# Two-layer forward pass: S5, delta-rule, gated linear attention, pooling, FFN

A Trainium2 kernel in Tile, and a series of changes to it. Each change is traced through the code, then its result is given.

Weights stream in by DMA on the sync queue, are split into high and low halves by ScalarE and VectorE, and feed `gemm`, which sums three products per block into a `pt` bank of PSUM. The normalised input `hs` takes one of the two slots of every tag `h0` to `h15` in pool `hp` and stays there until the last `gate` has read it; the other slots serve scratch tiles, `ys` and gate outputs. The generators `s5`, `dn_gates` and `dn_pair` are advanced by `pump` between gemms, so their VectorE, ScalarE and small matmul work lies among the large matmuls and uses the `side` banks. Results are merged through `br`, `ys`, `ydn` and the gates, and two FFNs, a gated linear attention and pooling block and a third FFN follow. Tile derives all semaphores from tile accesses and gives a slot to a new tile only when one of its tag's slots is free.

## The kernel

This version passes the check below. Parts that the changes do not touch are left out, as marked.

~~~python
import math
from contextlib import ExitStack
import numpy as np
import concourse.bass as bass
import concourse.tile as tile
from concourse import mybir
from concourse._compat import with_exitstack
F32 = mybir.dt.float32
F32R = mybir.dt.float32r
I32 = mybir.dt.int32
AF = mybir.ActivationFunctionType
ALU = mybir.AluOpType
PSUM = bass.MemoryType.PSUM
P = 128
T = 256
D = 2048
KT = D // P
EPS = 1e-6
HEADS = 8
FT = 44
NS = 32
PC = {}
_n = 0
for _name, _w in (
    ("mix_norm", 16), ("ffn_norm", 16), ("final_norm", 16), ("ffn1_norm", 16), ("mix_norm_2", 16),
    ("ffn2_norm", 16), ("final_norm_2", 16), ("s5_d", 8), ("dn_conv", 96), ("ffn_conv", 264),
    ("dn_norm", 1), ("pool_scale", 8), ("b_alpha", 4), ("gla_norm", 2), ("s5_re", 32), ("s5_im", 32),
    ("log_dt", 32), ("a_log", 8), ("dt_bias", 8),
):
    PC[_name] = (_n, _w)
    _n += _w
NPC = _n
CC = {}
_n = 0
for _name, _w in (("utri", P), ("lowmask", P), ("lev", 7 * P), ("lev0t", P)):
    CC[_name] = (_n, _w)
    _n += _w
NCC = _n
NC1 = P
@with_exitstack
def tile_kernel(ctx: ExitStack, tc: tile.TileContext, A, out, cfg=None):
    nc = tc.nc
    act, dve, pe, pool_e, sp = nc.scalar, nc.vector, nc.tensor, nc.gpsimd, nc.sync
    cfg = cfg or {}
    stop = cfg.get("stop")
    const = ctx.enter_context(tc.tile_pool(name="const", bufs=1))
    wp = ctx.enter_context(tc.tile_pool(name="wp", bufs=3))
    hp = ctx.enter_context(tc.tile_pool(name="hp", bufs=2))
    xp = ctx.enter_context(tc.tile_pool(name="xp", bufs=1))
    ev = ctx.enter_context(tc.tile_pool(name="ev", bufs=2))
    pg = ctx.enter_context(tc.tile_pool(name="pg", bufs=4, space=PSUM))
    px = ctx.enter_context(tc.tile_pool(name="px", bufs=4, space=PSUM))
    def bank():
        return px.tile([P, 512], F32, tag="side", name="side")
    def v3(ap, b):
        return ap.rearrange("p (a b) -> p a b", b=b)
    prm = const.tile([P, NPC], F32, name="prm")
    def quarter(q, name, keep=None):
        t = xp.tile([P, 4, T], F32, tag=f"x{q}", name=f"{name}{q}")
        if keep is not None:
            keep.append(t)
        return [t[:, i, :] for i in range(4)]
    def load_w(src, n=1024):
        raw = wp.tile([P, n], F32, tag="wr", bufs=cfg.get("wr", 4), name="wr")
        sp.dma_start(out=raw, in_=src)
        return raw
    x0, xq0 = [], []
    for q in range(4):
        t = xp.tile([P, 4, T], F32, tag=f"x{q}", name=f"x{q}")
# ... lines 70 to 75 left out
    def par(name, i=0, n=1):
        o, _ = PC[name]
        return prm[:, o + i : o + i + n]
    ones_mean = const.tile([P, P], F32, name="ones_mean")
    pool_e.memset(ones_mean, 1.0 / D)
    ones = const.tile([P, P], F32, name="ones")
    pool_e.memset(ones, 1.0)
    epst = const.tile([P, 2], F32, name="epst")
    pool_e.memset(epst[:, 0:1], EPS)
    pool_e.memset(epst[:, 1:2], EPS * EPS * P)
    warm = const.tile([P, 2], F32, name="warm")
    def warm_sqrt():
        act.activation(warm, epst, AF.Sqrt)
    warm_sqrt()
    ident = const.tile([P, P], F32, name="ident")
    sp.dma_start(out=ident, in_=A["ident"])
    def split_w(src, n=1024):
        raw = load_w(src, n)
        hi = wp.tile([P, n], F32R, tag="wh", bufs=cfg.get("wh", 3), name="wh")
        lo = wp.tile([P, n], F32R, tag="wl", bufs=cfg.get("wl", 3), name="wl")
        with tc.high_priority(offset=cfg.get("hpo", 600)):
            act.copy(out=hi, in_=raw)
            dve.tensor_tensor(out=lo, in0=raw, in1=hi.bitcast(F32), op=ALU.subtract)
        return hi, lo
    def split_x(dst, src):
        act.copy(out=dst[:, 0, :], in_=src)
        dve.tensor_tensor(out=dst[:, 1, :], in0=src, in1=dst[:, 0, :].bitcast(F32), op=ALU.subtract)
    def mm3(ps, wh, wl, xt, first, last):
        pe.matmul(ps, wl, xt[:, 0, :], start=first, stop=False)
        pe.matmul(ps, wh, xt[:, 1, :], start=False, stop=False)
        pe.matmul(ps, wh, xt[:, 0, :], start=False, stop=last)
    def gemm(srcs, xts):
        ps = pg.tile([P, T], F32, tag="pt", name="pt")
        n = len(xts)
        k = 0
        for s in srcs:
            hi, lo = split_w(s)
            h3, l3 = v3(hi, P), v3(lo, P)
            for j in range(8):
                mm3(ps, h3[:, j, :], l3[:, j, :], xts[k], k == 0, k == n - 1)
                k += 1
        return ps
    def gemm2(srcs, xts):
        ps = pg.tile([P, 2, T], F32, tag="pt", name="pt2")
        n = len(xts)
        k = 0
        for s in srcs:
            hi, lo = s if isinstance(s, tuple) else [v3(a, P) for a in split_w(s)]
            for j in range(min(8, n - k)):
                pe.matmul(ps.rearrange("p a b -> p (a b)"), hi[:, j, :], xts[k].rearrange("p a b -> p (a b)"),
                          start=k == 0, stop=False, skip_group_check=True)
                pe.matmul(ps[:, 0, :], lo[:, j, :], xts[k][:, 0, :], start=False, stop=k == n - 1,
                          skip_group_check=True)
                k += 1
        return ps
    def low_half(ps, scale=1.0):
        t = ev.tile([P, T], F32, tag="e0", bufs=3, name="lowh")
        act.activation(t, ps[:, 1, :], AF.Copy, scale=scale)
        return t
    def join(o, ps):
        add(o, ps[:, 0, :], low_half(ps))
    def gemm_f32(raws, xs):
        ps = pg.tile([P, T], F32, tag="pt", name="pt")
        for i, raw in enumerate(raws):
            r3 = v3(raw, P)
            for j in range(8):
                k = 8 * i + j
                pe.matmul(ps, r3[:, j, :], xs[k], start=k == 0, stop=k == len(xs) - 1)
        return ps
    def rsqrt(r, s, t):
        act.activation(r, s, AF.Sqrt)
        dve.reciprocal(out=r, in_=r)
        mul(t, s, r)
        mul(t, t, r)
        ts(t, t, -0.5, ALU.mult, 1.5, ALU.add)
        mul(r, r, t)
    def rstd_of(acc, pre=None, ps=None):
        if ps is None:
            ps = bank()
            pe.matmul(ps[:, :T], ones_mean, acc, start=True, stop=True)
        r = ev.tile([P, T], F32, tag="rstd", bufs=2, name="rstd")
        a = ev.tile([P, T], F32, tag="e0", bufs=3, name="ra")
        b = ev.tile([P, T], F32, tag="e1", bufs=3, name="rb")
# ... lines 159 to 166 left out
    def square(k, xk, acc):
        if k == 0:
            act.activation(acc, xk, AF.Square)
        else:
            sq = ev.tile([P, T], F32, tag="sq", name="sq")
            act.activation(sq, xk, AF.Square)
            dve.tensor_tensor(out=acc, in0=acc, in1=sq, op=ALU.add)
    def rstd_tok(acc, pre=None, sb=True):
        ps = bank()
        for t in range(2):
            pe.matmul(ps[:, t : t + 1], acc[:, P * t : P * t + P], ones_mean[:, 0:1], start=True, stop=True)
        c = ev2.tile([P, 4, 2], F32, tag="rc", bufs=2, name="rc")
        s_, r, t_, o = (c[:, i, :] for i in range(4))
# ... lines 180 to 189 left out
        rd = ev2.tile([P, 2, P], F32, tag="rdg", bufs=1, name="rdg")
# ... lines 191 to 196 left out
        b = ev.tile([P, T], F32, tag="rstd", bufs=2, name="rstd")
# ... lines 198 to 200 left out
        def __init__(self):
            self.acc = None
        def add(self, k, xk):
            if k == 0:
                self.acc = new_acc()
            square(k, xk, self.acc)
            if k == KT - 2:
                act.activation(warm, self.acc[:, 0:2], AF.Sqrt)
        def rstd(self):
            return rstd_tok(self.acc)[0]
    def norm_block(k, xk, gain):
        g = par(gain, k)
        h = hp.tile([P, 2, T], F32R, tag=f"h{k}", name=f"h{k}")
        act.activation(h[:, 0, :], xk, AF.Copy, scale=g)
        dve.scalar_tensor_tensor(out=h[:, 1, :], in0=xk, scalar=g, in1=h[:, 0, :].bitcast(F32),
                                 op0=ALU.mult, op1=ALU.subtract)
        return h
    def new_acc():
        return ev2.tile([P, T], F32, tag="acc", bufs=2, name="acc")
    def scratch(i, shape, name):
        return hp.tile(shape, F32, tag=f"h{8 + i}", name=name)
    lanes = [[], []]
    side = lanes[0]
    credit = [0.0]
    def pump(n):
        credit[0] += n
        while credit[0] >= 1.0:
            credit[0] -= 1.0
            for lane in lanes:
                while lane:
                    try:
                        next(lane[0])
                        break
                    except StopIteration:
                        lane.pop(0)
    def drain():
        while any(lanes):
            pump(1)
    def mul(o, a, b):
        dve.tensor_tensor(out=o, in0=a, in1=b, op=ALU.mult)
    def add(o, a, b):
        dve.tensor_tensor(out=o, in0=a, in1=b, op=ALU.add)
    def sub(o, a, b):
        dve.tensor_tensor(out=o, in0=a, in1=b, op=ALU.subtract)
    def ts(o, a, s1, op0, s2=None, op1=None):
        if op1 is None:
            dve.tensor_scalar(out=o, in0=a, scalar1=s1, scalar2=None, op0=op0)
        else:
            dve.tensor_scalar(out=o, in0=a, scalar1=s1, scalar2=s2, op0=op0, op1=op1)
    def stt(o, a, s, b, op0, op1):
        dve.scalar_tensor_tensor(out=o, in0=a, scalar=s, in1=b, op0=op0, op1=op1)
    MAGIC = 12582912.0
# ... lines 253 to 272 left out
    def log1p_exp_negabs(o, src, tmp):
        e, z, z2 = o, tmp(), tmp()
        act.activation(e, src, AF.Abs)
        act.activation(e, e, AF.Exp, scale=-1.0)
        ts(z, e, 2.0, ALU.add)
        dve.reciprocal(out=z, in_=z)
        mul(z, z, e)
        mul(z2, z, z)
        ts(o, z2, 2.0 / 17.0, ALU.mult)
        for k in range(7, 0, -1):
            stt(o, o, 2.0 / (2 * k + 1), z2, ALU.add, ALU.mult)
        stt(o, o, 2.0, z, ALU.add, ALU.mult)
    def wsrc(name, b, n=2):
        return [A[name][n * b + i] for i in range(n)]
    mctx = ExitStack()
    mp = mctx.enter_context(tc.tile_pool(name="mp", bufs=1))
# ... lines 289 to 291 left out
    for q in range(4):
        sq = [hp.tile([P, 2, T], F32, tag=f"h{2 * q + i}", name="sq0") for i in range(2)]
# ... lines 294 to 300 left out
    u = mp.tile([P, 8, T], F32, tag="g0", name="u")
# ... lines 302 to 307 left out
    for k in range(KT):
        h = hp.tile([P, 2, T], F32R, tag=f"h{k}", name=f"h{k}")
# ... lines 310 to 312 left out
    def gemm_u():
        for b in range(nu, 8):
            ps = gemm(wsrc("w_u", b), hs)
            act.copy(out=u[:, b, :], in_=ps)
    ys = [None] * 8
    def put_ys(kt):
        y = hp.tile([P, 2, T], F32R, tag=f"h{kt if kt < 4 else kt + 4}", name=f"ys{kt}")
        split_x(y, u[:, kt, :])
        ys[kt] = y
    cst = mctx.enter_context(tc.tile_pool(name="cst", bufs=1))
    cs_t = [cst.tile([P, NC1], F32, name="cs_t")]
    sp.dma_start(out=cs_t[0], in_=A["cst"][:, :NC1])
    def con(name, i=0, n=P):
        o = CC[name][0] + i * P
        return cs_t[0][:, o : o + n] if o < NC1 else cs_t[1][:, o - NC1 : o - NC1 + n]
    ea = cst.tile([P, 8], F32, name="ea")
    s5ctx = ExitStack()
    sp_ = s5ctx.enter_context(tc.tile_pool(name="s5", bufs=2))
    def s5():
# ... lines 332 to 334 left out
        def tmp(dt=F32, w=NS):
            i = cnt[0]
            cnt[0] += 1
            t = pts[i // 12][:, cw * (i % 12) : cw * (i % 12) + w]
            return t if dt is F32 else t.bitcast(dt)
# ... lines 340 to 347 left out
        mag = cst.tile([P, NS], F32, name="mag")
# ... lines 349 to 396 left out
        mul(den, lr, lr)
        mul(t1, li, li)
        add(den, den, t1)
        dve.reciprocal(out=den, in_=den)
        mul(t1, nr, lr)
        mul(t2, ni, li)
        add(kr, t1, t2)
        mul(kr, kr, den)
        mul(t1, ni, lr)
        mul(t2, nr, li)
        sub(ki, t1, t2)
        mul(ki, ki, den)
        pw = cst.tile([P, 3, 8, NS], F32, name="pw")
        def unit(l, cc, ss):
            mul(t1, cc, cc)
            mul(t2, ss, ss)
            add(t1, t1, t2)
            ts(t1, t1, -0.5, ALU.mult, 1.5, ALU.add)
            mul(pw[:, 0, l, :], cc, t1)
            mul(pw[:, 1, l, :], ss, t1)
            ts(pw[:, 2, l, :], pw[:, 1, l, :], -1.0, ALU.mult)
        unit(0, co, so)
        for l in range(1, 8):
            a, b = pw[:, 0, l - 1, :], pw[:, 1, l - 1, :]
            mul(co, a, a)
            mul(so, b, b)
            sub(co, co, so)
            mul(so, a, b)
            ts(so, so, 2.0, ALU.mult)
            unit(l, co, so)
        yield
        cc_ = mp.tile([P, NS, 2, 32], F32, tag="z", name="cmat")
        sp.dma_start(out=cc_, in_=A["s5_c"])
        w = mp.tile([P, 2, NS, 32], F32, tag="g1", name="wsm")
        krb = kr.unsqueeze(2).to_broadcast([P, NS, 32])
        kib = ki.unsqueeze(2).to_broadcast([P, NS, 32])
        ta, tb = w[:, 0], w[:, 1]
        mul(ta, cc_[:, :, 0, :], kib)
        mul(tb, cc_[:, :, 1, :], krb)
        mul(cc_[:, :, 0, :], cc_[:, :, 0, :], krb)
        for i in range(2):
            t3 = scratch(4 + i, [P, 16, 32], "t3")
            ci = cc_[:, 16 * i : 16 * i + 16]
            mul(t3, ci[:, :, 1, :], kib[:, 16 * i : 16 * i + 16])
            sub(ci[:, :, 0, :], ci[:, :, 0, :], t3)
        stt(cc_[:, :, 1, :], ta, -1.0, tb, ALU.mult, ALU.subtract)
        yield
        wr, wi = w[:, 0], w[:, 1]
        dve.memset(wr[:, :, 0:1], 1.0)
        dve.memset(wi[:, :, 0:1], 0.0)
        for l in range(5):
            n_ = 1 << l
            cb = pw[:, 0, l, :].unsqueeze(2).to_broadcast([P, NS, n_])
            sb = pw[:, 1, l, :].unsqueeze(2).to_broadcast([P, NS, n_])
            ta, tb = (scratch(4 + i, [P, NS, 16], "t3")[:, :, :n_] for i in range(2))
            mul(ta, wr[:, :, :n_], cb)
            mul(tb, wi[:, :, :n_], sb)
            sub(wr[:, :, n_ : 2 * n_], ta, tb)
            mul(ta, wr[:, :, :n_], sb)
            mul(tb, wi[:, :, :n_], cb)
            add(wi[:, :, n_ : 2 * n_], ta, tb)
        yield
        for kt in range(8):
            xs = [scratch(j, [P, 2, T], "xs") for j in range(4)]
            for j in range(4):
                s_ = 4 * kt + j
                bm = sp_.tile([P, 2, P], F32, tag="bm", bufs=2, name="bm")
                sp.dma_start(out=bm, in_=A["s5_b"][s_])
                pb = bank()
                p2 = v3(pb, T)
                for c in range(2):
                    pe.matmul(p2[:, c, :], bm[:, c, :], u[:, kt, :], start=True, stop=True)
                wt = sp_.tile([P, 2, T], F32, tag="wt", name="wt")
                act.copy(out=wt[:, :, 0:32], in_=w[:, :, s_, :])
                for l in range(5, 8):
                    n_ = 1 << l
                    tm = sp_.tile([P, 2, P], F32, tag="tm", name="tm")
                    cc1, ss1, ns1 = (pw[:, i, l, s_ : s_ + 1] for i in range(3))
                    act.activation(tm[:, 0, :n_], wt[:, 0, :n_], AF.Copy, scale=cc1)
                    act.activation(tm[:, 1, :n_], wt[:, 0, :n_], AF.Copy, scale=ss1)
                    stt(wt[:, 0, n_ : 2 * n_], wt[:, 1, :n_], ns1, tm[:, 0, :n_], ALU.mult, ALU.add)
                    stt(wt[:, 1, n_ : 2 * n_], wt[:, 1, :n_], cc1, tm[:, 1, :n_], ALU.mult, ALU.add)
                yield
                wre = wt[:, 0, :].unsqueeze(1).to_broadcast([P, 2, T])
                wim = wt[:, 1, :].unsqueeze(1).to_broadcast([P, 2, T])
                t1 = scratch(4, [P, 2, T], "t1")
                t2 = scratch(5, [P, 2, T], "t2")
                mul(t1, p2, wre)
                mul(t2, p2, wim)
                add(t1[:, 0, :], t1[:, 0, :], t2[:, 1, :])
                sub(t1[:, 1, :], t1[:, 1, :], t2[:, 0, :])
                yield
                zz = scratch(6, [P, 2, T], "zz")
                mb = mag[:, s_ : s_ + 1].to_broadcast([P, T])
                for c in range(2):
                    dve.tensor_tensor_scan(out=zz[:, c, :], data0=mb, data1=t1[:, c, :], initial=0.0,
                                           op0=ALU.mult, op1=ALU.add)
                t1 = scratch(4, [P, 2, T], "t1")
                t2 = scratch(5, [P, 2, T], "t2")
                mul(t1, zz, wre)
                mul(t2, zz, wim)
                sub(xs[j][:, 0, :], t1[:, 0, :], t2[:, 1, :])
                add(xs[j][:, 1, :], t1[:, 1, :], t2[:, 0, :])
                yield
            yp = bank()
            for c in range(2):
                for j in range(4):
                    pe.matmul(yp[32 * j : 32 * j + 32, :T], cc_[:, 4 * kt + j, c, :], xs[j][:, c, :],
                              start=c == 0, stop=c == 1, tile_position=(0, 32 * j))
            y = u[:, kt, :]
            stt(y, y, par("s5_d", kt), yp[:, :T], ALU.mult, ALU.add)
            act.activation(y, y, AF.Gelu)
            if kt < 4:
                put_ys(kt)
            yield
    side.append(s5())
    pump(cfg.get("pre", 5))
    gemm_u()
    if stop == "s5":
        drain()
        o = ev.tile([P, 8, T], F32, tag="dbg", bufs=1, name="dbg")
        for k in range(8):
            add(o[:, k, :], ys[k][:, 0, :].bitcast(F32), ys[k][:, 1, :].bitcast(F32))
            sp.dma_start(out=out[k], in_=o[:, k, :])
        s5ctx.close()
        mctx.close()
        return
    cpool = [None]
    def conv(ps, rstd, taps, n, dst):
        e = ps
        if rstd is not None:
            e = cpool[0].tile([P, T], F32, tag="e3", bufs=2, name="ce")
            join(e, ps)
            mul(e, e, rstd)
        act.activation(dst, e, AF.Copy, scale=taps(n - 1))
        for i in range(1, n):
            stt(dst[:, i:], e[:, : T - i], taps(n - 1 - i), dst[:, i:], ALU.mult, ALU.add)
    rate, rate2 = cfg.get("rate", 2), cfg.get("rate2", 4)
    qk, vv = [], []
    for hd in range(HEADS):
        t = mp.tile([P, 2, T], F32, tag=f"qk{hd}", name=f"qk{hd}")
        v = mp.tile([P, T], F32, tag=f"v{hd}", name=f"v{hd}")
        for part, dst in ((0, t[:, 1, :]), (1, t[:, 0, :]), (2, v)):
            b = 3 * hd + part
            if b % cfg.get("nat", 100) == cfg.get("nat", 100) - 1:
                ps = gemm_f32([load_w(s) for s in wsrc("w_qkv", b)], x0)
            else:
                ps = gemm(wsrc("w_qkv", b), hs)
            act.copy(out=dst, in_=ps)
            pump(rate)
        qk.append(t)
        vv.append(v)
    raw = wp.tile([P, KT * 16], F32, tag="wr", bufs=cfg.get("wr", 4), name="wba")
    sp.dma_start(out=raw, in_=A["w_ba"])
    bh = wp.tile([P, KT * 16], F32R, tag="wh", bufs=cfg.get("wh", 3), name="wbah")
    bl = wp.tile([P, KT * 16], F32R, tag="wl", bufs=cfg.get("wl", 3), name="wbal")
    act.copy(out=bh, in_=raw)
    sub(bl, raw, bh.bitcast(F32))
    ps = pg.tile([P, T], F32, tag="pt", name="pt")
    for k in range(KT):
        mm3(ps[:16, :], v3(bh, 16)[:, k, :], v3(bl, 16)[:, k, :], hs[k], k == 0, k == KT - 1)
    ba = cst.tile([16, T], F32, name="ba")
    act.copy(out=ba, in_=ps[:16, :])
    beta = cst.tile([P, 2, 8], F32, name="beta")
    gc = cst.tile([P, 2, 8], F32, name="gc")
    ngc = cst.tile([P, 2, 8], F32, name="ngc")
    negc = cst.tile([P, 2, 8], F32, name="negc")
    etl = cst.tile([P, 8], F32, name="etl")
    def dn_gates():
        pt = bank()
        p3 = v3(pt[:, :32], 16)
        for t in range(2):
            pe.transpose(p3[:, t, :], ba[:, P * t : P * t + P], ident[:16, :16])
        sm = cst.tile([P, 6, 2, 8], F32, name="sm")
        act.activation(beta, p3[:, :, 0:8], AF.Sigmoid)
        xa, g = sm[:, 0], sm[:, 1]
        add(xa, p3[:, :, 8:16], par("dt_bias", 0, 8).unsqueeze(1).to_broadcast([P, 2, 8]))
        cnt = [2]
        def tmp():
            cnt[0] += 1
            return sm[:, cnt[0] - 1].rearrange("p a b -> p (a b)")
        x2, g2 = (a.rearrange("p a b -> p (a b)") for a in (xa, g))
        log1p_exp_negabs(g2, x2, tmp)
        stt(g2, x2, 0.0, g2, ALU.max, ALU.add)
        stt(g, g, -1.0, ea.unsqueeze(1).to_broadcast([P, 2, 8]), ALU.mult, ALU.mult)
        yield
        pc = bank()
        pe.matmul(pc[:, :16], con("utri"), g2, start=True, stop=True)
        pe.matmul(pc[:, 16:24], ones, g[:, 0, :], start=True, stop=True)
        f = lambda a: a.rearrange("p a b -> p (a b)")
        dve.tensor_copy(out=f(gc), in_=pc[:, :16])
        ts(f(ngc), f(gc), -1.0, ALU.mult)
        act.activation(f(negc), f(gc), AF.Exp)
        ts(f(negc), f(negc), -1.0, ALU.mult)
        sub(etl, pc[:, 16:24], gc[:, 0, :])
        act.activation(etl, etl, AF.Exp)
        yield
    br = []
    for m in range(KT):
        ps = gemm(wsrc("w_gs", m), hs)
        if m % 4 == 0:
            br += quarter(m // 4, "br")
        t = br[m]
        act.activation(t, ps, AF.Sigmoid)
        pump(rate)
    zt = mp.tile([P, 8, T], F32, tag="zt", name="zt")
    for m in range(8):
        ps = gemm(wsrc("w_z", m), hs)
        act.activation(zt[:, m, :], ps, AF.Silu)
        pump(rate)
    gts = [hp.tile([P, 2, T], F32, tag=f"h{4 + i}", name=f"gd{i}") for i in range(4)]
    gts = [t[:, i, :] for t in gts for i in range(2)]
    def gate(m, t):
        ps = gemm(wsrc("w_gd", m), hs)
        act.activation(t, ps, AF.Sigmoid)
    for m in range(8):
        gate(m, gts[m])
        pump(rate)
    drain()
    for kt in range(4, 8):
        put_ys(kt)
    s5ctx.close()
    dctx = ExitStack()
    dp = dctx.enter_context(tc.tile_pool(name="dn", bufs=1))
    cs_t.append(dp.tile([P, NCC - NC1], F32, name="cs_d"))
    sp.dma_start(out=cs_t[1], in_=A["cst"][:, NC1:])
    dsc2 = mp.tile([P, 2048], F32, tag="z", name="dsc2")
    ydn = [None] * HEADS
    mean_v = cst.tile([P, P], F32, name="mean_v")
    pool_e.memset(mean_v, 1.0 / P)
    eps_q = cst.tile([P, P], F32, name="eps_q")
    pool_e.memset(eps_q, EPS * P)
    def bc4(a):
        return a.unsqueeze(1).to_broadcast([P, 4, P])
    def dn_pair(h0):
        ch = h0 // 2 % 2
        for h in range(h0, h0 + 2):
            for part, t in ((0, qk[h][:, 1, :]), (1, qk[h][:, 0, :]), (2, vv[h])):
                b = 3 * h + part
                c = ev.tile([P, T], F32, tag="e1", bufs=3, name="cc")
                conv(t, None, lambda i: par("dn_conv", 4 * b + i), 4, c)
                act.activation(t, c, AF.Silu)
            yield
        dtd, nt, x, xt, at = (v3(a, P) if a is not None else scratch(4 + ch, [P, 4, P], "dsc4")
                                 for a in dsl[4 * ch : 4 * ch + 4] + [None])
        qg = dp.tile([P, 2, P], F32, tag="qg", bufs=2, name="qg")
        ssk = dp.tile([P, 8, 4], F32, tag="ssk", bufs=2, name="ssk")
        for hh in range(2):
            h = h0 + hh
            gd = dp.tile([P, 2, P], F32, tag="gd", bufs=1, name="gd")
            for t in range(2):
                act.activation(gd[:, t, :], ident, AF.Copy, scale=gc[:, t, h : h + 1])
            gp = bank()
            g3 = v3(gp[:, :T], P)
            pe.matmul(gp[:, :T], ones, gd.rearrange("p a b -> p (a b)"), start=True, stop=True)
            for t in range(2):
                stt(dtd[:, 2 * hh + t, :], g3[:, t, :], ngc[:, t, h : h + 1], con("lowmask"), ALU.add, ALU.add)
            act.activation(qg[:, hh, :], g3[:, 1, :], AF.Exp)
            mul(qg[:, hh, :], qg[:, hh, :], qk[h][:, 1, P:])
        act.activation(dtd, dtd, AF.Exp)
        yield
        kqs = []
        for hh in range(2):
            h = h0 + hh
            kq = bank()
            kq4 = kq.rearrange("p (t c i) -> p t c i", t=2, c=2)
            kqs.append(kq4)
            for t in range(2):
                pe.matmul(kq4[:, t], qk[h][:, 0, P * t : P * t + P], qk[h][:, :, P * t : P * t + P],
                          start=True, stop=True)
                gj = dp.tile([P, P], F32, tag="junk", bufs=1, name="junk")
                dve.scalar_tensor_tensor(out=gj, in0=kq4[:, t, 0, :], scalar=1.0, in1=ident,
# ... lines 669 to 684 left out
        for hh in range(2):
            for t in range(2):
                q = 2 * hh + t
                stt(nt[:, q, :], kqs[hh][:, t, 0, :], brk2[:, q : q + 1], dtd[:, q, :], ALU.mult, ALU.mult)
                stt(at[:, q, :], kqs[hh][:, t, 1, :], rk[:, q : q + 1], dtd[:, q, :], ALU.mult, ALU.mult)
        yield
        pt = bank()
        p4 = v3(pt, P)
        for q in range(4):
            pe.transpose(p4[:, q, :], nt[:, q, :], ident)
        stt(x, p4, -1.0, bc4(con("lev", 0)), ALU.mult, ALU.mult)
        add(x, x, bc4(ident))
        stt(xt, nt, -1.0, bc4(con("lev0t")), ALU.mult, ALU.mult)
        add(xt, xt, bc4(ident))
        yield
        for l in range(1, 7):
            pa = v3(bank(), P)
            for q in range(4):
                pe.matmul(pa[:, q, :], nt[:, q, :], x[:, q, :], start=True, stop=True)
            p1 = dtd
            mul(p1, pa, bc4(con("lev", l)))
            yield
            pb = v3(bank(), P)
            for q in range(4):
                pe.matmul(pb[:, q, :], p1[:, q, :], xt[:, q, :], start=True, stop=True)
            sub(xt, xt, pb)
            yield
            if l < 6:
                pc = v3(bank(), P)
                for q in range(4):
                    pe.transpose(pc[:, q, :], xt[:, q, :], ident)
                act.copy(out=x, in_=pc)
        for hh in range(2):
            h = h0 + hh
            pv = bank()
            pv3 = v3(pv, P)
            for t in range(2):
                pe.transpose(pv3[:, t, :], vv[h][:, P * t : P * t + P], ident)
            pe.transpose(pv3[:, 2, :], qk[h][:, 0, :P], ident)
            vt = v3(dsc2[:, 1024 + 512 * ch : 1408 + 512 * ch], P)
            q = 2 * hh
            for t in range(2):
                act.activation(vt[:, t, :], pv3[:, t, :], AF.Copy, scale=nk[:, q + t : q + t + 1])
            act.activation(vt[:, 2, :], pv3[:, 2, :], AF.Copy, scale=etk[:, q : q + 1])
            yield
            pu = bank()
            pu3 = v3(pu, P)
            st = x if hh == 0 else dtd
            vn0, s1, v1, vn1 = (st[:, i, :] for i in range(4))
            pe.matmul(pu3[:, 0, :], xt[:, q, :], vt[:, 0, :], start=True, stop=True)
            act.activation(vn0, pu3[:, 0, :], AF.Copy, scale=brk[:, q : q + 1])
            pe.matmul(pu3[:, 1, :], vt[:, 2, :], vn0, start=True, stop=True)
            act.copy(out=s1, in_=pu3[:, 1, :])
            yield
            pe.matmul(pu3[:, 2, :], qk[h][:, 0, P:], s1, start=True, stop=True)
            stt(v1, pu3[:, 2, :], negc[:, 1, h : h + 1], vt[:, 1, :], ALU.mult, ALU.add)
            pe.matmul(pu3[:, 3, :], xt[:, q + 1, :], v1, start=True, stop=True)
            act.activation(vn1, pu3[:, 3, :], AF.Copy, scale=brk[:, q + 1 : q + 2])
            yield
            po = bank()
            pe.matmul(po[:, :P], vn0, at[:, q, :], start=True, stop=True)
            pe.matmul(po[:, P:T], s1, qg[:, hh, :], start=True, stop=False)
            pe.matmul(po[:, P:T], vn1, at[:, q + 1, :], start=False, stop=True)
            sq = v3(dsc2[:, 512 * ch : 512 * ch + 512], T)
            act.activation(sq[:, 0, :], po[:, :T], AF.Square)
            act.activation(sq[:, 1, :], qk[h][:, 1, :], AF.Square)
            pr = bank()
            pe.matmul(pr[:, :T], eps_q, sq[:, 1, :], start=True, stop=False)
            pe.matmul(pr[:, :T], mean_v, sq[:, 0, :], start=False, stop=True)
            r = dp.tile([P, T], F32, tag="rd", bufs=2, name="rd")
            act.activation(r, pr[:, :T], AF.Sqrt, bias=epst[:, 1:2])
# ... lines 756 to 758 left out
            y = mp.tile([P, 2, T], F32R, tag=f"qk{h}", name=f"ydn{h}")
            split_x(y, zt[:, h, :])
            ydn[h] = y
            yield
    dsc = [mp.tile([P, 4, 512], F32, tag=f"g{i}", name=f"dsc{i}") for i in range(2)]
    dsl = [d[:, i, :] for d in dsc for i in range(4)]
    side.append(dn_gates())
    pump(2)
    for h0 in range(0, HEADS, 2):
        lanes[h0 // 2 % 2].append(dn_pair(h0))
    for m in range(KT):
        pa = gemm(wsrc("w_glu", 2 * m, 1), ys[:8])
        pb = gemm(wsrc("w_glu", 2 * m + 1, 1), ys[:8])
        t = ev.tile([P, T], F32, tag="e0", bufs=3, name="glu")
        act.activation(t, pb, AF.Sigmoid)
        mul(t, pa, t)
        mul(br[m], br[m], t)
        pump(rate2)
    g2 = [hp.tile([P, 2, T], F32, tag=f"h{i}", name=f"ge{i}") for i in range(4)]
    gts += [t[:, i, :] for t in g2 for i in range(2)]
    for m in range(8, KT):
        gate(m, gts[m])
        pump(rate2)
    drain()
    mg = []
    for m in range(KT):
        gm = gts[m]
        ps = gemm(wsrc("w_dn", m, 1), ydn)
        t = ev.tile([P, T], F32, tag="e0", bufs=3, name="mg")
        mul(t, ps, gm)
        add(t, t, br[m])
        y = hp.tile([P, 2, T], F32R, tag=f"h{m}", name=f"mg{m}")
        split_x(y, t)
        mg.append(y)
    dctx.close()
    mctx.close()
    ev2 = ctx.enter_context(tc.tile_pool(name="ev2", bufs=2))
    xs_, xq = [], []
    nrm = Norm()
    hs = [None] * KT
    for m in range(KT):
        if m % 4 == 0:
            xi4 = ev2.tile([P, 4, T], F32, tag="xin", bufs=1, name="xin")
# ... lines 802 to 813 left out
    def ffn(up, down, hs, rstd, conv_w, scale, fin):
        with tc.tile_pool(name="hid", bufs=2) as hd:
            cpool[0] = hd
            late = [rstd]
            def up_group(c):
                tiles = []
                for i in range(max(8 * c - 4, 0), 8 * c + 4):
                    a = ev.tile([P, T], F32, tag="e1", bufs=3, name="fa")
                    b = ev2.tile([P, T], F32, tag="e2", bufs=2, name="fb")
# ... lines 823 to 836 left out
                    y = hd.tile([P, 2, T], F32R, tag=f"hid{i % 8}", name=f"hid{i}")
                    split_x(y, a)
                    tiles.append(y)
                    pump(1)
                return tiles
            def put(m, ps, last):
                if scale is None:
                    lo = low_half(ps)
                    add(xs_[m], ps[:, 0, :], xs_[m])
                else:
                    lo = low_half(ps, scale)
                    stt(xs_[m], ps[:, 0, :], scale, xs_[m], ALU.mult, ALU.add)
                add(xs_[m], xs_[m], lo)
                if last:
                    fin(m)
            def down_group(c, tiles):
                if len(tiles) == 8:
                    for m in range(KT):
                        put(m, gemm2([A[down][KT * (c - 1) + 8 + m]], tiles), c == 5)
                    return
                for m2 in range(KT // 2):
                    hi, lo = split_w(A[down][m2])
                    h3, l3 = v3(hi, P), v3(lo, P)
                    for j in range(2):
                        ps = gemm2([(h3[:, 4 * j : 4 * j + 4, :], l3[:, 4 * j : 4 * j + 4, :])], tiles)
                        put(2 * m2 + j, ps, False)
# ... lines 863 to 871 left out
    def fin1(m):
        n1.add(m, xs_[m])
        act.activation(xs_[m], xs_[m], AF.Copy, scale=par("final_norm", m))
        h2[m] = norm_block(m, xs_[m], "ffn1_norm")
        n2.add(m, xs_[m])
    ffn("f_up", "f_down", hs, nrm.rstd, "ffn_conv", None, fin1)
    hs = h2
    def late1():
        r1, c1 = rstd_tok(n1.acc)
        r2, _ = rstd_tok(n2.acc, pre=c1)
        def scale_x():
            for k in range(KT):
                mul(xs_[k], xs_[k], r1)
                if k % 4 == 3:
                    yield
        side.append(scale_x())
        return r2
# ... lines 889 to 894 left out
    def fin2(m):
        h3[m] = norm_block(m, xs_[m], "mix_norm_2")
        n3.add(m, xs_[m])
# ... lines 898 to 904 left out
    gp_ = m2.enter_context(tc.tile_pool(name="gla", bufs=1))
    cst2 = gp_.tile([P, NC2], F32, name="cst2")
    sp.dma_start(out=cst2, in_=A["cst2"])
    wal = gp_.tile([16, 4, P], F32, name="wal")
    sp.dma_start(out=wal, in_=A["w_alpha"])
    wpl = gp_.tile([P, 4, 2, T], F32, name="wpl")
# ... lines 911 to 915 left out
    mean_g = gp_.tile([P, P], F32, name="mean_g")
    pool_e.memset(mean_g, 1.0 / 256.0)
    raw = wp.tile([P, KT * 16], F32, tag="wr", bufs=cfg.get("wr", 4), name="wgr")
    sp.dma_start(out=raw, in_=A["w_r"])
    bh = wp.tile([P, KT * 16], F32R, tag="wh", bufs=cfg.get("wh", 3), name="wgrh")
    bl = wp.tile([P, KT * 16], F32R, tag="wl", bufs=cfg.get("wl", 3), name="wgrl")
    act.copy(out=bh, in_=raw)
    sub(bl, raw, bh.bitcast(F32))
    ps = pg.tile([P, T], F32, tag="pt", name="pt")
# ... lines 925 to 927 left out
    gr = gp_.tile([16, T], F32, name="gr")
    mul(gr, ps[:16, :], rm[:16, :])
    sg = gp_.tile([P, 8, T], F32, name="sg")
    ymix = [None] * KT
    def gla_head(hd, q, k, vts):
# ... lines 933 to 938 left out
        def tmp():
            cnt[0] += 1
            return lg[1][:, cnt[0], :]
# ... lines 942 to 947 left out
        bl_ = gp_.tile([P, 8], F32, tag="bl", bufs=2, name="bl")
# ... lines 949 to 958 left out
        qp = gp_.tile([P, 3, P], F32, tag="qp", bufs=2, name="qp")
# ... lines 960 to 967 left out
        ktt = gp_.tile([P, 3, P], F32, tag="ktt", bufs=2, name="ktt")
# ... lines 969 to 981 left out
        sc = gp_.tile([P, 2, P], F32, tag="sc", bufs=2, name="sc")
# ... lines 983 to 985 left out
        st = gp_.tile([P, 3, T], F32, tag="st", bufs=1, name="st")
# ... lines 987 to 1008 left out
        r = gp_.tile([P, T], F32, tag="rg", bufs=2, name="rg")
# ... lines 1010 to 1015 left out
    for hd in range(4):
        hq = gp_.tile([P, T], F32, name=f"gq{hd}")
        hk = gp_.tile([P, T], F32, name=f"gk{hd}")
        hv = [gp_.tile([P, T], F32, name=f"gv{hd}_{f}") for f in range(2)]
# ... lines 1020 to 1028 left out
    def pool_group(g, up):
        w = 1 << g
        cur = up
        for i in range(g + 1):
            n = 1 << i
            nx = gp_.tile([P, 2, 16 + T], F32, tag="pw", bufs=2, name="pw")
# ... lines 1035 to 1037 left out
        pl = gp_.tile([P, 2, T], F32, tag="pl", bufs=1, name="pl")
# ... lines 1039 to 1041 left out
        for d in range(2):
            for c in range(2):
                pe.matmul(pp[:, d, :], wpl[:, g, c, P * d : P * d + P], pl[:, c, :], start=c == 0, stop=c == 1)
            y = hp.tile([P, 2, T], F32R, tag=f"h{2 * g + d}", name=f"yp{g}_{d}")
# ... lines 1046 to 1049 left out
    for g in range(4):
        up = gp_.tile([P, 2, 16 + T], F32, tag="up", bufs=2, name="up")
# ... lines 1052 to 1067 left out
    for m in range(8):
        y = hp.tile([P, 2, T], F32R, tag=f"h{8 + m}", name=f"yg{m}")
# ... lines 1070 to 1083 left out
    def fin3(m):
        n5.add(m, xs_[m])
        act.activation(xs_[m], xs_[m], AF.Copy, scale=par("final_norm_2", m))
# ... lines 1087 to 1094 left out
def layout(i):
    f = {k: np.asarray(v) for k, v in i.items()}
    def kn(w):
        k, n = w.shape
        a = w.reshape(k // 1024, 8, P, n // P, P).transpose(3, 0, 2, 1, 4)
        return np.ascontiguousarray(a).reshape(-1, P, 1024)
    def vec(v):
        return v.reshape(-1, P).T
# ... lines 1103 to 1110 left out
    def blocks(w):
        return w.reshape(w.shape[0], -1, P).transpose(2, 1, 0)
    qkv = np.stack([np.arange(P) + P * (h + 8 * part) for h in range(HEADS) for part in range(3)]).reshape(-1)
    F = FT * P
# ... lines 1115 to 1117 left out
    def st(a):
        return a.reshape(NS, 2, 64).transpose(1, 2, 0).reshape(P, NS)
# ... lines 1120 to 1131 left out
    b = np.zeros((8, 4, 4, 2, 16, 2, 2, 64), np.float32)
    for r, n in enumerate(("s5_b_re", "s5_b_im")):
        a = f[n][0].reshape(8, 4, 2, 64, 16)
        for j in range(4):
# ... lines 1136 to 1138 left out
    def cols(w, *parts):
        return w[:, np.concatenate([np.arange(a, b) for a, b in parts])]
# ... lines 1141 to 1144 left out
    def narrow(a):
        return np.ascontiguousarray(a.reshape(KT, P, 16).transpose(1, 0, 2)).reshape(P, KT * 16)
# ... lines 1147 to 1153 left out
    def down(a):
        main = a[4 * P :].reshape(5, 8, P, KT, P).transpose(0, 3, 2, 1, 4).reshape(-1, P, 1024)
        head = a[: 4 * P].reshape(4, P, 8, 2, P).transpose(2, 1, 3, 0, 4).reshape(-1, P, 1024)
        return np.concatenate([head, main])
# ... lines 1158 to 1174 left out
def consts2():
    c = np.zeros((P, NC2), np.float32)
    i, j = np.arange(P)[:, None], np.arange(P)[None, :]
    c[:, 0:P] = ((i <= j) & (i // 64 == j // 64)).astype(np.int32).view(np.float32)
    t = np.arange(T)
    c[:, P : P + T] = t % 64 != 0
    for g in range(4):
        c[:, P + T + g * T : P + 2 * T + g * T] = 1.0 / np.minimum(t + 1, 2 << g)
    c[:, P + 5 * T] = np.arange(P) < 64
    c[:, P + 5 * T + 1] = np.arange(P) >= 64
    return c
def consts():
    c = np.zeros((P, NCC), np.float32)
    i, j = np.arange(P)[:, None], np.arange(P)[None, :]
    def put(name, m, k=0):
        c[:, CC[name][0] + k * P : CC[name][0] + (k + 1) * P] = m
    put("utri", i <= j)
    put("lowmask", np.where(i <= j, 0.0, -1e30))
    for l in range(7):
        n = 1 << l
        m = (i // (2 * n) == j // (2 * n)) & (i // n % 2 == 1) & (j // n % 2 == 0)
        put("lev", m, l)
        if l == 0:
            put("lev0t", m.T)
    return c
def kernel(**inputs):
    import concourse.bacc as _bacc
    from concourse.bass_utils import run_bass_kernel_spmd as _run
    arrays = {f"in_{n}": np.ascontiguousarray(a) for n, a in layout(inputs).items()}
    nc = _bacc.Bacc("TRN2", target_bir_lowering=False, num_devices=1)
    aps = {n[3:]: nc.dram_tensor(n, a.shape, mybir.dt.from_np(a.dtype), kind="ExternalInput").ap()
           for n, a in arrays.items()}
    out = nc.dram_tensor("out", (KT, P, T), F32, kind="ExternalOutput").ap()
    with tile.TileContext(nc) as tc:
        tile_kernel(tc, aps, out)
    r = _run(nc, [arrays], core_ids=[0])
    got = np.asarray(r.results[0]["out"])
    return np.ascontiguousarray(got.reshape(D, T).T).reshape(1, T, D)
~~~

## The check

Each version is built for the chip and then run in the instruction-level simulator with its race detector on. The run must end, and the outputs must be finite and agree with the reference within bounds. A version can fail by a data race (a PSUM bank conflict among them), a semaphore race, a deadlock, NaN or inf, wrong values, a read of memory that it has not written, or a refusal by the build. The simulator fills memory that was never written with NaN and refuses most reads of bytes that still belong to an earlier tile. Tile gives a tile its slot at its first write; tiles of one tag take their slots in the order in which the code first writes them, while other ready work may be reordered; a deadlock over slots is found when the kernel is built.

## Change 1, to the kernel above

~~~diff
--- before.py
+++ after.py
@@ -457,7 +457,8 @@
             add(wi[:, :, n_ : 2 * n_], ta, tb)
         yield
         for kt in range(8):
-            xs = [scratch(j, [P, 2, T], "xs") for j in range(4)]
+            xa = [scratch(j, [P, 2, T], "xa") for j in range(4)]
+            xb = [scratch(j, [P, 2, T], "xb") for j in range(4)]
             for j in range(4):
                 s_ = 4 * kt + j
                 bm = sp_.tile([P, 2, P], F32, tag="bm", bufs=2, name="bm")
@@ -491,18 +492,18 @@
                 for c in range(2):
                     dve.tensor_tensor_scan(out=zz[:, c, :], data0=mb, data1=t1[:, c, :], initial=0.0,
                                            op0=ALU.mult, op1=ALU.add)
-                t1 = scratch(4, [P, 2, T], "t1")
-                t2 = scratch(5, [P, 2, T], "t2")
-                mul(t1, zz, wre)
-                mul(t2, zz, wim)
-                sub(xs[j][:, 0, :], t1[:, 0, :], t2[:, 1, :])
-                add(xs[j][:, 1, :], t1[:, 1, :], t2[:, 0, :])
+                mul(xa[j], zz, wre)
+                mul(xb[j], zz, wim)
                 yield
             yp = bank()
-            for c in range(2):
+            cre, cim = cc_[:, 4 * kt : 4 * kt + 4, 0, :], cc_[:, 4 * kt : 4 * kt + 4, 1, :]
+            cneg = sp_.tile([P, 4, 32], F32, tag="cneg", bufs=1, name="cneg")
+            act.activation(cneg, cre, AF.Copy, scale=-1.0)
+            for i, (cm, xx) in enumerate(((cre, [t[:, 0, :] for t in xa]), (cneg, [t[:, 1, :] for t in xb]),
+                                          (cim, [t[:, 1, :] for t in xa]), (cim, [t[:, 0, :] for t in xb]))):
                 for j in range(4):
-                    pe.matmul(yp[32 * j : 32 * j + 32, :T], cc_[:, 4 * kt + j, c, :], xs[j][:, c, :],
-                              start=c == 0, stop=c == 1, tile_position=(0, 32 * j))
+                    pe.matmul(yp[32 * j : 32 * j + 32, :T], cm[:, j, :], xx[j],
+                              start=i == 0, stop=i == 3, tile_position=(0, 32 * j))
             y = u[:, kt, :]
             stt(y, y, par("s5_d", kt), yp[:, :T], ALU.mult, ALU.add)
             act.activation(y, y, AF.Gelu)
~~~

The change keeps the products `zz*wre` and `zz*wim` in `xa` and `xb`, drops the `sub` and `add` that formed `xs`, and sums four matmul groups into `yp`, one of them on `cneg`. Two things are to be checked: whether tags `h8` to `h11` have a slot for `xb` beside `xa` and the live `hs`, and whether the four groups in `yp` carry the signs of the old sum.

`scratch(j, ...)` puts `xa[j]` and `xb[j]` on the same tag, `h8` for j = 0. Pool `hp` has `bufs=2`, and `hs[8]` already holds one slot. `mul(xa[j], zz, wre)` takes the second, so `mul(xb[j], zz, wim)` needs a third at kt = 0, j = 0.

`xa[0]` is last read by the third group into `yp`. That group accumulates on the bytes of the second group, which reads `xb[0]`. `hs[8]` is last read by `gate` at m = 15. The `pt` tiles of gates 8 to 15 are first written after those of the `w_glu` gemms, and the first of these reads `ys[0]`, which `put_ys` makes from `u` after `yp`. Both holders of `h8` therefore wait for `xb[0]`, and `xb[0]` waits for one of them: the circle is closed.

The old operands were `t1[0] - t2[1]` and `t1[1] + t2[0]`. The groups `cre` on `xa` part 0, `cneg` on `xb` part 1, `cim` on `xa` part 1 and `cim` on `xb` part 0 carry the same signs, but are never completed.

Verdict: it deadlocks.

Result: the version deadlocked.

~~~text
DeadlockException: Deadlock detected!
Tile cneg_1941 (needed by I-1942, InstActivation from kernel.py::501) is waiting for a slot of tag 'cneg' (without tag= or offset=, a tile's tag is its name) of pool 's5' (bufs=1); all of that tag's slots are held by cneg_1401.
Tile dsc2_5697 (needed by I-6579, InstActivation from kernel.py::751) is waiting for a slot of tag 'z' of pool 'mp' (bufs=1); all of that tag's slots are held by cmat_517.
Tile wt_1151 (needed by I-1152, InstTensorCopy from kernel.py::471) is waiting for a slot of tag 'wt' (without tag= or offset=, a tile's tag is its name) of pool 's5' (bufs=2); all of that tag's slots are held by wt_897, wt_992.
Tile xb_888 (needed by I-986, InstTensorTensor from kernel.py::240) is waiting for a slot of tag 'h8' of pool 'hp' (bufs=2); all of that tag's slots are held by h8_284, xa_884.
[cut]
~~~

## Change 2, to the kernel above

~~~diff
--- before.py
+++ after.py
@@ -457,7 +457,8 @@
             add(wi[:, :, n_ : 2 * n_], ta, tb)
         yield
         for kt in range(8):
-            xs = [scratch(j, [P, 2, T], "xs") for j in range(4)]
+            xa = [scratch(j, [P, 2, T], "xa") for j in range(4)]
+            xb = [scratch(j, [P, 2, T], "xb") for j in range(4)]
             for j in range(4):
                 s_ = 4 * kt + j
                 bm = sp_.tile([P, 2, P], F32, tag="bm", bufs=2, name="bm")
@@ -491,18 +492,18 @@
                 for c in range(2):
                     dve.tensor_tensor_scan(out=zz[:, c, :], data0=mb, data1=t1[:, c, :], initial=0.0,
                                            op0=ALU.mult, op1=ALU.add)
-                t1 = scratch(4, [P, 2, T], "t1")
-                t2 = scratch(5, [P, 2, T], "t2")
-                mul(t1, zz, wre)
-                mul(t2, zz, wim)
-                sub(xs[j][:, 0, :], t1[:, 0, :], t2[:, 1, :])
-                add(xs[j][:, 1, :], t1[:, 1, :], t2[:, 0, :])
+                mul(xa[j], zz, wre)
+                mul(xb[j], zz, wim)
                 yield
             yp = bank()
-            for c in range(2):
+            cre, cim = cc_[:, 4 * kt : 4 * kt + 4, 0, :], cc_[:, 4 * kt : 4 * kt + 4, 1, :]
+            cneg = sp_.tile([P, 4, 32], F32, tag="cneg", bufs=1, name="cneg")
+            act.activation(cneg, cre, AF.Copy, scale=-1.0)
+            for i, (cm, xx) in enumerate(((cre, [t[:, 0, :] for t in xa]), (cneg, [t[:, 1, :] for t in xb]),
+                                          (cim, [t[:, 1, :] for t in xa]), (cim, [t[:, 0, :] for t in xb]))):
                 for j in range(4):
-                    pe.matmul(yp[32 * j : 32 * j + 32, :T], cc_[:, 4 * kt + j, c, :], xs[j][:, c, :],
-                              start=c == 0, stop=c == 1, tile_position=(0, 32 * j))
+                    pe.matmul(yp[32 * j : 32 * j + 32, :T], cm[:, j, :], xx[j],
+                              start=i == 0, stop=i == 3, tile_position=(0, 32 * j))
             y = u[:, kt, :]
             stt(y, y, par("s5_d", kt), yp[:, :T], ALU.mult, ALU.add)
             act.activation(y, y, AF.Gelu)
@@ -610,11 +611,12 @@
         ps = gemm(wsrc("w_gd", m), hs)
         act.activation(t, ps, AF.Sigmoid)
     for m in range(8):
+        if m == 7:
+            drain()
+            for kt in range(8):
+                put_ys(kt)
         gate(m, gts[m])
         pump(rate)
-    drain()
-    for kt in range(4, 8):
-        put_ys(kt)
     s5ctx.close()
     dctx = ExitStack()
     dp = dctx.enter_context(tc.tile_pool(name="dn", bufs=1))
~~~

The change replaces `xs` by `xa`, `xb` and four matmul groups into `yp`, and moves the `drain()` that ends `s5` ahead of the last of the first eight gates, with `put_ys` then run for all eight. Two things are to be checked: whether tags `h8` to `h11` can hold `xa`, `xb` and `hs` together, and whether `put_ys`, still called inside `s5`, may run again for `kt < 4`.

Tag `h8` of `hp` has two slots. `hs[8]` keeps one, `xa[0]` takes the other at `mul(xa[j], zz, wre)`, and `xb[0]`, also `scratch(0)`, asks for a third in the next line. `xa[0]` stays until the third group into `yp`, which follows the second group on the same bytes, and the second group reads `xb[0]`. `hs[8]` stays until `gate` at m = 15, whose `pt` tile comes after those of the `w_glu` gemms; these read `ys`, made from `u` after `yp`. Each holder waits for `xb[0]`, so its slot never comes. Moving `drain()` ahead of gate 7 alters neither holder: gates 8 to 15 still stand behind `w_glu`.

For `kt < 4`, `put_ys` is written twice. The first `ys` tile is read only inside `split_x`, by the subtract on `dst[:, 0, :]`, because `ys[kt]` is rebound before a gemm uses it. Its slot returns, and the second tile holds the same value. The repetition is harmless; the build deadlocks at `xb[0]` in the first `kt`.

Verdict: it deadlocks.

Result: the version deadlocked.

~~~text
DeadlockException: Deadlock detected!
Tile cneg_1941 (needed by I-1942, InstActivation from kernel.py::501) is waiting for a slot of tag 'cneg' (without tag= or offset=, a tile's tag is its name) of pool 's5' (bufs=1); all of that tag's slots are held by cneg_1401.
Tile dsc2_5709 (needed by I-6591, InstActivation from kernel.py::752) is waiting for a slot of tag 'z' of pool 'mp' (bufs=1); all of that tag's slots are held by cmat_517.
Tile wt_1151 (needed by I-1152, InstTensorCopy from kernel.py::471) is waiting for a slot of tag 'wt' (without tag= or offset=, a tile's tag is its name) of pool 's5' (bufs=2); all of that tag's slots are held by wt_897, wt_992.
Tile xb_888 (needed by I-986, InstTensorTensor from kernel.py::240) is waiting for a slot of tag 'h8' of pool 'hp' (bufs=2); all of that tag's slots are held by h8_284, xa_884.
[cut]
~~~

## Change 3, to the kernel above

~~~diff
--- before.py
+++ after.py
@@ -457,7 +457,8 @@
             add(wi[:, :, n_ : 2 * n_], ta, tb)
         yield
         for kt in range(8):
-            xs = [scratch(j, [P, 2, T], "xs") for j in range(4)]
+            xa = [scratch(j, [P, 2, T], "xa") for j in range(4)]
+            xb = [scratch(4 + j, [P, 2, T], "xb") for j in range(4)]
             for j in range(4):
                 s_ = 4 * kt + j
                 bm = sp_.tile([P, 2, P], F32, tag="bm", bufs=2, name="bm")
@@ -479,35 +480,32 @@
                 yield
                 wre = wt[:, 0, :].unsqueeze(1).to_broadcast([P, 2, T])
                 wim = wt[:, 1, :].unsqueeze(1).to_broadcast([P, 2, T])
-                t1 = scratch(4, [P, 2, T], "t1")
-                t2 = scratch(5, [P, 2, T], "t2")
+                t1, t2 = (hp.tile([P, 2, T], F32, tag=f"h{i}", name="t12") for i in (3 * (j % 2), 1))
                 mul(t1, p2, wre)
                 mul(t2, p2, wim)
                 add(t1[:, 0, :], t1[:, 0, :], t2[:, 1, :])
                 sub(t1[:, 1, :], t1[:, 1, :], t2[:, 0, :])
                 yield
-                zz = scratch(6, [P, 2, T], "zz")
+                zz = hp.tile([P, 2, T], F32, tag="h2", name="zz")
                 mb = mag[:, s_ : s_ + 1].to_broadcast([P, T])
                 for c in range(2):
                     dve.tensor_tensor_scan(out=zz[:, c, :], data0=mb, data1=t1[:, c, :], initial=0.0,
                                            op0=ALU.mult, op1=ALU.add)
-                t1 = scratch(4, [P, 2, T], "t1")
-                t2 = scratch(5, [P, 2, T], "t2")
-                mul(t1, zz, wre)
-                mul(t2, zz, wim)
-                sub(xs[j][:, 0, :], t1[:, 0, :], t2[:, 1, :])
-                add(xs[j][:, 1, :], t1[:, 1, :], t2[:, 0, :])
+                mul(xa[j], zz, wre)
+                mul(xb[j], zz, wim)
                 yield
             yp = bank()
-            for c in range(2):
+            cre, cim = cc_[:, 4 * kt : 4 * kt + 4, 0, :], cc_[:, 4 * kt : 4 * kt + 4, 1, :]
+            cneg = sp_.tile([P, 4, 32], F32, tag="cneg", bufs=1, name="cneg")
+            act.activation(cneg, cre, AF.Copy, scale=-1.0)
+            for i, (cm, xx) in enumerate(((cre, [t[:, 0, :] for t in xa]), (cneg, [t[:, 1, :] for t in xb]),
+                                          (cim, [t[:, 1, :] for t in xa]), (cim, [t[:, 0, :] for t in xb]))):
                 for j in range(4):
-                    pe.matmul(yp[32 * j : 32 * j + 32, :T], cc_[:, 4 * kt + j, c, :], xs[j][:, c, :],
-                              start=c == 0, stop=c == 1, tile_position=(0, 32 * j))
+                    pe.matmul(yp[32 * j : 32 * j + 32, :T], cm[:, j, :], xx[j],
+                              start=i == 0, stop=i == 3, tile_position=(0, 32 * j))
             y = u[:, kt, :]
             stt(y, y, par("s5_d", kt), yp[:, :T], ALU.mult, ALU.add)
             act.activation(y, y, AF.Gelu)
-            if kt < 4:
-                put_ys(kt)
             yield
     side.append(s5())
     pump(cfg.get("pre", 5))
@@ -610,11 +608,12 @@
         ps = gemm(wsrc("w_gd", m), hs)
         act.activation(t, ps, AF.Sigmoid)
     for m in range(8):
+        if m == 7:
+            drain()
+            for kt in range(8):
+                put_ys(kt)
         gate(m, gts[m])
         pump(rate)
-    drain()
-    for kt in range(4, 8):
-        put_ys(kt)
     s5ctx.close()
     dctx = ExitStack()
     dp = dctx.enter_context(tc.tile_pool(name="dn", bufs=1))
~~~

The change sums `yp` from `xa`, `xb` and `cneg`, moves `t1`, `t2` and `zz` to tags `h0` to `h3`, and defers every `put_ys` to a drain before gate 7. Two things are to be checked: whether every tile on `h0` to `h3` and `h8` to `h15` finds a slot while `hs` is live, and whether the four groups in `yp` equal the old sum over `xs`.

`hs[k]` keeps one of two slots on each of `h0` to `h15`. In the other slots stand `t1` on `h0` or `h3`, `t2` on `h1`, `zz` on `h2`, `xa` on `h8` to `h11` and `xb` on `h12` to `h15`, one tile per tag. `t2` ends at the `sub`, `t1` at the two scans, `zz` at the two `mul` lines, `xa` and `xb` at the sixteen matmuls into `yp`; none of these readers needs a later tile of its tag. The `t3` tiles end before the `kt` loop, and the kernel above already placed `ys` beside `hs` on `h0` to `h3`, so `sq0` gives way. `put_ys` now follows `drain()`, when `h0` to `h3` and `h8` to `h11` are vacated.

The old sum was `cre*(xa0 - xb1) + cim*(xa1 + xb0)`; the four groups are its four terms, with `cneg` supplying the minus. For each j, `start` is set once, on partitions 32j to 32j+31. The Trainium skill's PSUM page says such a matmul clears written-bits only in the quadrants it writes, so groups two to four accumulate.

Verdict: it passes the check.

Result: the version passed the check.

## Change 4, on top of change 3

~~~diff
--- before.py
+++ after.py
@@ -32,7 +32,7 @@
 NPC = _n
 CC = {}
 _n = 0
-for _name, _w in (("utri", P), ("lowmask", P), ("lev", 7 * P), ("lev0t", P)):
+for _name, _w in (("utri", P), ("lowmask", P), ("levt", 7 * P), ("lev0", P)):
     CC[_name] = (_n, _w)
     _n += _w
 NCC = _n
@@ -104,6 +104,7 @@
         pe.matmul(ps, wl, xt[:, 0, :], start=first, stop=False)
         pe.matmul(ps, wh, xt[:, 1, :], start=False, stop=False)
         pe.matmul(ps, wh, xt[:, 0, :], start=False, stop=last)
+    slices = [0]
     def gemm(srcs, xts):
         ps = pg.tile([P, T], F32, tag="pt", name="pt")
         n = len(xts)
@@ -114,6 +115,8 @@
             for j in range(8):
                 mm3(ps, h3[:, j, :], l3[:, j, :], xts[k], k == 0, k == n - 1)
                 k += 1
+                if slices[0] and k % 4 == 0:
+                    pump(slices[0] / 4 * 16 / 16)
         return ps
     def gemm2(srcs, xts):
         ps = pg.tile([P, 2, T], F32, tag="pt", name="pt2")
@@ -531,17 +534,21 @@
             stt(dst[:, i:], e[:, : T - i], taps(n - 1 - i), dst[:, i:], ALU.mult, ALU.add)
     rate, rate2 = cfg.get("rate", 2), cfg.get("rate2", 4)
     qk, vv = [], []
+    man = ExitStack()
     for hd in range(HEADS):
+        if hd == cfg.get('m0', 1):
+            man.enter_context(tc.manual_schedule(engines={mybir.EngineType.PE}))
         t = mp.tile([P, 2, T], F32, tag=f"qk{hd}", name=f"qk{hd}")
         v = mp.tile([P, T], F32, tag=f"v{hd}", name=f"v{hd}")
         for part, dst in ((0, t[:, 1, :]), (1, t[:, 0, :]), (2, v)):
             b = 3 * hd + part
+            if b == cfg.get("dly", 4):
+                slices[0] = rate
             if b % cfg.get("nat", 100) == cfg.get("nat", 100) - 1:
                 ps = gemm_f32([load_w(s) for s in wsrc("w_qkv", b)], x0)
             else:
                 ps = gemm(wsrc("w_qkv", b), hs)
             act.copy(out=dst, in_=ps)
-            pump(rate)
         qk.append(t)
         vv.append(v)
     raw = wp.tile([P, KT * 16], F32, tag="wr", bufs=cfg.get("wr", 4), name="wba")
@@ -596,12 +603,10 @@
             br += quarter(m // 4, "br")
         t = br[m]
         act.activation(t, ps, AF.Sigmoid)
-        pump(rate)
     zt = mp.tile([P, 8, T], F32, tag="zt", name="zt")
     for m in range(8):
         ps = gemm(wsrc("w_z", m), hs)
         act.activation(zt[:, m, :], ps, AF.Silu)
-        pump(rate)
     gts = [hp.tile([P, 2, T], F32, tag=f"h{4 + i}", name=f"gd{i}") for i in range(4)]
     gts = [t[:, i, :] for t in gts for i in range(2)]
     def gate(m, t):
@@ -613,7 +618,6 @@
             for kt in range(8):
                 put_ys(kt)
         gate(m, gts[m])
-        pump(rate)
     s5ctx.close()
     dctx = ExitStack()
     dp = dctx.enter_context(tc.tile_pool(name="dn", bufs=1))
@@ -691,24 +695,20 @@
         p4 = v3(pt, P)
         for q in range(4):
             pe.transpose(p4[:, q, :], nt[:, q, :], ident)
-        stt(x, p4, -1.0, bc4(con("lev", 0)), ALU.mult, ALU.mult)
+        stt(x, p4, -1.0, bc4(con("lev0")), ALU.mult, ALU.mult)
         add(x, x, bc4(ident))
-        stt(xt, nt, -1.0, bc4(con("lev0t")), ALU.mult, ALU.mult)
+        stt(xt, nt, -1.0, bc4(con("levt", 0)), ALU.mult, ALU.mult)
         add(xt, xt, bc4(ident))
+        n = nt
+        act.copy(out=n, in_=p4)
         yield
         for l in range(1, 7):
             pa = v3(bank(), P)
             for q in range(4):
-                pe.matmul(pa[:, q, :], nt[:, q, :], x[:, q, :], start=True, stop=True)
+                pe.matmul(pa[:, q, :], n[:, q, :], xt[:, q, :], start=True, stop=True)
             p1 = dtd
-            mul(p1, pa, bc4(con("lev", l)))
-            yield
-            pb = v3(bank(), P)
-            for q in range(4):
-                pe.matmul(pb[:, q, :], p1[:, q, :], xt[:, q, :], start=True, stop=True)
-            sub(xt, xt, pb)
-            yield
-            if l < 6:
+            mul(p1, pa, bc4(con("levt", l)))
+            if l > 1:
                 pc = v3(bank(), P)
                 for q in range(4):
                     pe.transpose(pc[:, q, :], xt[:, q, :], ident)
@@ -772,13 +772,13 @@
         act.activation(t, pb, AF.Sigmoid)
         mul(t, pa, t)
         mul(br[m], br[m], t)
-        pump(rate2)
     g2 = [hp.tile([P, 2, T], F32, tag=f"h{i}", name=f"ge{i}") for i in range(4)]
     gts += [t[:, i, :] for t in g2 for i in range(2)]
     for m in range(8, KT):
         gate(m, gts[m])
-        pump(rate2)
     drain()
+    slices[0] = 0
+    man.close()
     mg = []
     for m in range(KT):
         gm = gts[m]
@@ -1192,9 +1192,9 @@
     for l in range(7):
         n = 1 << l
         m = (i // (2 * n) == j // (2 * n)) & (i // n % 2 == 1) & (j // n % 2 == 0)
-        put("lev", m, l)
+        put("levt", m.T, l)
         if l == 0:
-            put("lev0t", m.T)
+            put("lev0", m)
     return c
 def kernel(**inputs):
     import concourse.bacc as _bacc
~~~

The change pumps side work inside `gemm`, fixes PE order with `manual_schedule`, and recasts the level loop of `dn_pair` on `n`, `xt` and `levt`. Two things are to be checked: whether `xt` holds the correction of every level 1 to 6 when the `pu3` matmuls read it, and whether the fixed PE order lets each matmul obtain its operands and bank without a circular wait.

`xt` begins as `ident` minus `nt` masked by `con("levt", 0)`, which covers blocks of two rows. The version it starts from updated `xt` in every level with matmuls into `pb` and `sub(xt, xt, pb)`. Both are deleted here. The new loop forms `pa` from `n` and `xt`, writes `mul(p1, pa, bc4(con("levt", l)))`, and for `l > 1` copies the transpose of `xt` to `x`; it has no write to `xt`. Afterwards `st` reuses `x` and `dtd`, the buffer of `p1`, so both results are overwritten unread. When `pu3` is formed from `xt[:, q, :]` and `xt[:, q + 1, :]`, the corrections of levels 1 to 6, blocks of 4 to 128 rows, are absent.

Pumped steps draw banks from `px`, while `gemm` fills one of four `pt` banks of `pg` and frees its weight slots by its own matmuls. Each `pa` and `pc` is read by the `mul` or `act.copy` directly below it. These waits point to earlier lines, so they close no circle. The kernel ends, and `ydn` carries wrong values for every head into `w_dn`.

Verdict: it gives wrong values.

Result: the version gave wrong values.

~~~text
output 0 (1, 256, 2048): relative error 6.670e-01 (under 2e-2 is asked for); farthest at (0, 140, 109): -18.031286239624023 for 23.087350845336914
~~~

## Change 5, to the kernel above

~~~diff
--- before.py
+++ after.py
@@ -486,7 +486,7 @@
                 add(t1[:, 0, :], t1[:, 0, :], t2[:, 1, :])
                 sub(t1[:, 1, :], t1[:, 1, :], t2[:, 0, :])
                 yield
-                zz = scratch(6, [P, 2, T], "zz")
+                zz = hp.tile([P, 2, T], F32, tag="h2", name="zz")
                 mb = mag[:, s_ : s_ + 1].to_broadcast([P, T])
                 for c in range(2):
                     dve.tensor_tensor_scan(out=zz[:, c, :], data0=mb, data1=t1[:, c, :], initial=0.0,
~~~

The change allocates the scan output `zz` in `s5` from tag `h2` in place of `scratch(6)`, which is tag `h14`. Two things are to be checked: whether `h2` has a slot for `zz` at every `kt`, given `hs[2]` and the `ys[2]` that `put_ys` writes there, and whether the `sq0` tile that used `h2` earlier is released before the first `zz` is written.

Tag `h2` has two slots, and `hs[2]` keeps one until `gate` at m = 15. For kt = 0, 1 and 2 the twelve `zz` tiles use the other in turn, each released after the two `mul` lines that read it. At the end of kt = 2, `put_ys(kt)` writes `ys[2]` on `h2`. The first `zz` of kt = 3 comes after it in code order and finds `hs[2]` and `ys[2]` in both slots.

`ys[2]` is read by all 32 `w_glu` gemms. Each also reads `ys[3]`, and `pt` has four slots, so without `ys[3]` at most four of them can start and none can end. `ys[3]` is split from `u[:, 3, :]` after the `yp` of kt = 3, which needs this `zz`. `hs[2]` waits for gates 8 to 15, whose `pt` tiles follow those of `w_glu`. `zz` thus waits for releases that wait for `zz`.

`sq0` is no obstacle: the kernel above already fits `ys[2]` beside `hs[2]` on `h2` after it. The build deadlocks at kt = 3.

Verdict: it deadlocks.

Result: the version deadlocked.

~~~text
DeadlockException: Deadlock detected!
Tile dsc2_5713 (needed by I-6595, InstActivation from kernel.py::750) is waiting for a slot of tag 'z' of pool 'mp' (bufs=1); all of that tag's slots are held by cmat_517.
Tile wt_2843 (needed by I-2844, InstTensorCopy from kernel.py::470) is waiting for a slot of tag 'wt' (without tag= or offset=, a tile's tag is its name) of pool 's5' (bufs=2); all of that tag's slots are held by wt_2581, wt_2744.
Tile zz_2666 (needed by I-2667, InstTensorScalarPtr from kernel.py::492) is waiting for a slot of tag 'h2' of pool 'hp' (bufs=2); all of that tag's slots are held by h2_260, ys2_2569.
Tile bm_3502 (needed by I-3503, InstDMACopy from kernel.py::464) is waiting for a slot of tag 'bm' (without tag= or offset=, a tile's tag is its name) of pool 's5' (bufs=2); all of that tag's slots are held by bm_3241, bm_3340.
[cut]
~~~

## Change 6, to the kernel above

~~~diff
--- before.py
+++ after.py
@@ -479,8 +479,7 @@
                 yield
                 wre = wt[:, 0, :].unsqueeze(1).to_broadcast([P, 2, T])
                 wim = wt[:, 1, :].unsqueeze(1).to_broadcast([P, 2, T])
-                t1 = scratch(4, [P, 2, T], "t1")
-                t2 = scratch(5, [P, 2, T], "t2")
+                t1, t2 = (hp.tile([P, 2, T], F32, tag=f"h{i}", name="t12") for i in (3 * (j % 2), 1))
                 mul(t1, p2, wre)
                 mul(t2, p2, wim)
                 add(t1[:, 0, :], t1[:, 0, :], t2[:, 1, :])
~~~

The change allocates the first `t1` and `t2` of each step in `s5` from tags `h0` or `h3` and `h1`, leaving the second pair on `scratch(4)` and `scratch(5)`. Two things are to be checked: whether `h0`, `h1` and `h3` have a free slot at every `kt` beside `hs` and the `ys` from `put_ys`, and whether both `zz` scans read `t1` before its slot is reused.

At kt = 0 the tags `h0`, `h1` and `h3` each hold `hs` in one slot, and `t1` or `t2` passes through the other. Then `put_ys(kt)` writes `ys[0]` on `h0`. At kt = 1, j = 0 the expression `3 * (j % 2)` is 0, so `t1` asks for `h0`, where `hs[0]` and `ys[0]` fill both slots.

`ys[0]` must serve all 32 `w_glu` gemms. Each of them also reads `ys[1]`, and with four `pt` slots no fifth gemm starts before one has ended. `ys[1]` comes from `u[:, 1, :]` after the `yp` of kt = 1, which needs the scans on this very `t1`. `hs[0]` is held for gates 8 to 15, whose `pt` tiles follow those of `w_glu`. The circle runs from `t1` through `yp`, `ys[1]` and `w_glu` back to `h0`.

Both scans read `t1[:, c, :]` from the first tile, and the later `t1 = scratch(4, ...)` is a separate tile on `h12`. Reuse of `h0` waits for both scans, so the data order holds. The build still deadlocks at kt = 1; `h1` and `h3` would block a tile only at later `kt`.

Verdict: it deadlocks.

Result: the version deadlocked.

~~~text
DeadlockException: Deadlock detected!
Tile dsc2_5713 (needed by I-6595, InstActivation from kernel.py::749) is waiting for a slot of tag 'z' of pool 'mp' (bufs=1); all of that tag's slots are held by cmat_517.
Tile wt_1697 (needed by I-1698, InstTensorCopy from kernel.py::470) is waiting for a slot of tag 'wt' (without tag= or offset=, a tile's tag is its name) of pool 's5' (bufs=2); all of that tag's slots are held by wt_1435, wt_1596.
Tile bm_2296 (needed by I-2297, InstDMACopy from kernel.py::464) is waiting for a slot of tag 'bm' (without tag= or offset=, a tile's tag is its name) of pool 's5' (bufs=2); all of that tag's slots are held by bm_2034, bm_2133.
Tile t12_1514 (needed by I-1516, InstTensorTensor from kernel.py::240) is waiting for a slot of tag 'h0' of pool 'hp' (bufs=2); all of that tag's slots are held by h0_252, ys0_1423.
[cut]
~~~
